# A change to a kernel

A Trainium2 kernel in raw Bass. Each change is traced through the code before it is run; then its result is given, and at the end why.

## The inputs

From the reference program:

~~~python
D_MODEL = 1024
BATCH = 1
SEQ = 256
DEPTH = 2
DEC_BATCH = 8
DEC_SEQ = 4
PAST_LEN = 256
PAGE_SIZE = 128
HEAD_DIM = 64
H_A = 8
H_B = 8
MIX_W_EVEN = (H_A + H_B) * HEAD_DIM
DIL_PATTERNS = ((128, 1), (512, 4), (2048, 16))
WINDOW_MAX = 2048
DIL_Q_BLOCK = 64
SB_Q_BLOCK = 128
SB_BIAS_INIT = -6.0
H_C = 4
DK_C = 128
DV_C = 128
H_D = 16
P_D = 64
N_D = 64
G_D = 4
D_INNER_D = H_D * P_D
CONV_W = 4
CONV_DIM = D_INNER_D + 2 * G_D * N_D
MIX_W_ODD = H_C * DV_C + D_INNER_D
IN_W_ODD = 2 * H_C * DK_C + 2 * H_C * DV_C + D_INNER_D + CONV_DIM + H_D
CHUNK = 64
D_FF = 2816
N_EXPERTS = 8
TOP_K = 2
D_FF_E = 3584
N_EVEN = (DEPTH + 1) // 2
N_ODD = DEPTH // 2
EPS = 1e-6
kernel_name = 'hybrid_dilated_stickbreak_hgrn2_mamba2_step'
~~~

The reference program's inputs, by name, type and shape:

~~~text
x_prompt: float32 [1, 256, 1024]
x_sample: float32 [8, 4, 1024]
cache_win_k: float32 [8, 1, 256, 8, 64]
cache_win_v: float32 [8, 1, 256, 8, 64]
cache_sb_k: float32 [20, 1, 128, 8, 64]
cache_sb_v: float32 [20, 1, 128, 8, 64]
page_table: int32 [8, 2]
state_hgrn: float32 [8, 1, 4, 128, 128]
state_ssm: float32 [8, 1, 16, 64, 64]
state_conv: float32 [8, 1, 3, 1536]
norm_mix_even: float32 [1, 1024]
w_in_even: float32 [1, 1024, 3072]
w_out_even: float32 [1, 1024, 1024]
sb_bias: float32 [1, 8]
norm_ffn_even: float32 [1, 1024]
w1_ffn: float32 [1, 1024, 2816]
w3_ffn: float32 [1, 1024, 2816]
w2_ffn: float32 [1, 2816, 1024]
norm_mix_odd: float32 [1, 1024]
w_in_odd: float32 [1, 1024, 4624]
hgrn_lb_logits: float32 [2, 512]
hgrn_gain: float32 [1, 512]
conv_w: float32 [1, 4, 1536]
conv_b: float32 [1, 1536]
dt_bias: float32 [1, 16]
a_log: float32 [1, 16]
d_skip: float32 [1, 16]
ssm_gain: float32 [1, 1024]
w_out_odd: float32 [1, 1536, 1024]
norm_ffn_odd: float32 [1, 1024]
w_router: float32 [1, 1024, 8]
we1: float32 [1, 8, 1024, 3584]
we3: float32 [1, 8, 1024, 3584]
we2: float32 [1, 8, 3584, 1024]
norm_final: float32 [1024]
~~~

## The kernel

This version passes the check below. Parts that the changes do not touch are left out, as marked.

~~~python
from contextlib import ExitStack
import concourse.bass as bass
import numpy as np
from concourse import mybir
F32 = mybir.dt.float32
F32R = mybir.dt.float32r
I32 = mybir.dt.int32
ALU = mybir.AluOpType
ACT = mybir.ActivationFunctionType
AX = mybir.AxisListType.X
P = 128
D = 1024
DC = D // P
TP = 256
NB, NT = 8, 4
TS = NB * NT
T = TP + TS
TILES = ((0, P), (P, P), (TP, TS))
# ... lines 19 to 27 left out
NE = 8
FE = 3584
FEC = FE // P
EPS = 1e-6
# ... lines 32 to 35 left out
CAP = 96
# ... lines 37 to 48 left out
VEC = {"norm_mix_even": 0, "norm_ffn_even": 8, "norm_mix_odd": 16, "norm_ffn_odd": 24, "norm_final": 32,
# ... lines 50 to 127 left out
    at, out = 0, {}
# ... lines 129 to 135 left out
    def up(self, by=1):
        self.total += by
        return self.sem, by
    def at(self, n):
        assert self.base + n > 0
        return self.sem, self.base + n
    def all(self):
        return self.sem, self.total
class Kernel:
# ... lines 145 to 150 left out
        self.ps = ctx.enter_context(nc.psum_tensor("ps", [P, 8, 512], F32))
# ... lines 152 to 158 left out
    def sb(self, ctx, name, shape, dt=F32):
        return ctx.enter_context(self.nc.sbuf_tensor(name, shape, dt))
# ... lines 161 to 171 left out
    def count(self, name):
        if name not in self.counts:
            self.counts[name] = Count(self.ctx.enter_context(self.nc.semaphore(name)))
        return self.counts[name]
# ... lines 176 to 179 left out
    def warm(self, pe, bank, times):
        for _ in range(times):
            pe.matmul(self.ps[:, bank, 0:T], self.const("ident"), self.ones_wide[:, :], start=True, stop=True)
    def const(self, name):
        a, b = self.core_at[name]
        return self.core[:, a:b]
# ... lines 186 to 200 left out
    def slot(self, n, how, width):
# ... lines 202 to 204 left out
        if how == "rows":
            return flat[:, 0:width * D].rearrange("p (k n) -> p k n", k=width)
        return flat.rearrange("p (k w n) -> p k w n", k=DC, w=2)
    def stream(self, sp, upto):
        for n in range(self.issued, min(upto, len(self.blocks))):
# ... lines 210 to 214 left out
            if how == "pair":
                for w, name in enumerate(("w1_ffn", "w3_ffn")):
                    part = self.ins[name][0].rearrange("(k p) n -> p k n", p=P)[:, :, 256 * src:256 * src + 256]
                    sp.dma_start(dst[:, :, w, :], part).then_inc(*loaded.up(16))
            else:
                sp.dma_start(dst, src).then_inc(*loaded.up(16))
            self.landed[n] = loaded.sem, loaded.total
            self.issued = n + 1
    def arrived(self, n):
        return self.landed[n]
def stage_load(k, bias, bias8, pages):
    nc, ins = k.nc, k.ins
    START = k.core_at["ones"][1]
    assert k.core_at["ident"] == (0, P) and START == 2 * P
    with ExitStack() as s:
        tok = k.sb(s, "tok", [P, 3, D])
# ... lines 231 to 237 stand in the diff
                sp.dma_start(k.core[:, 0:START], ins["core_tables"][:, 0:START]).then_inc(*const_in.up(16))
                sp.dma_start(tok[:, 0:2, :], ins["x_prompt"][0].rearrange("(t p) d -> p t d", p=P)).then_inc(*x_in.up(16))
                sp.dma_start(tok[0:TS, 2, :], ins["x_sample"].rearrange("b t d -> (b t) d")).then_inc(*x_in.up(16))
                k.stream(sp, 1)
                sp.dma_start(k.core[:, START:], ins["core_tables"][:, START:]).then_inc(*k.count("tables_in").up(16))
                sp.dma_start(k.attn[:, :], ins["attn_tables"]).then_inc(*k.count("tables_in").up(16))
                sp.dma_start(pages[:, :], ins["page_table"].rearrange("b j -> (b j)").unsqueeze(0)).then_inc(*k.count("pages_in").up(16))
                sp.dma_start(bias8[:, :], ins["sb_bias"].rearrange("a h -> h a")).then_inc(*k.count("bias_in").up(16))
                sp.dma_start(bias[:, :], ins["sb_bias"].broadcast_to([P, 8])).then_inc(*k.count("bias_in").up(16))
            @block.scalar
# ... lines 248 to 256 stand in the diff
                for _ in range(WARM):
                    pe.matmul(k.ps[:, 6, 0:T], k.ones_wide[:, 0:P], k.ones_wide[:, :], start=True, stop=True)
                pe.wait_ge(*const_in.at(16))
# ... lines 260 to 267 stand in the diff
                        mm = pe.transpose(k.ps[:, 1 + c % 4, a:a + n], tok[0:n, i, P * c:P * c + P], ident[0:n, 0:n])
# ... lines 269 to 284 stand in the diff
    def square(self, act, c):
        act.activation(self.k.act[:, c, :], self.k.residual[:, c, :], ACT.Square).then_inc(*self.squared.up())
    def sum(self, pe, c):
        pe.wait_ge(*self.squared.at(c + 1))
        pe.matmul(self.k.ps[:, 0, 0:T], self.k.const("ones"), self.k.act[:, c, :], start=c == 0, stop=c == DC - 1)
    def sums(self, pe):
        for c in range(DC):
            self.sum(pe, c)
# ... lines 293 to 298 stand in the diff
    def roots(self, act, split=None):
# ... lines 300 to 309 stand in the diff
                    split.round_pieces(act, c)
                act.wait_ge(*self.normed.at(c + 1))
                act.copy(self.parts[0][:, c, :], self.k.act[:, c, :]).then_inc(*self.rounded.up())
    def apply(self, dve):
        k, parts = self.k, self.parts
# ... lines 315 to 322 stand in the diff
                                     ALU.mult, ALU.mult).then_inc(*self.normed.up())
            if parts and c >= 1:
                take_rest(c - 1)
        if parts:
            take_rest(DC - 1)
    def await_chunk(self, pe, c):
        pe.wait_ge(*(self.rest if self.parts else self.normed).at(c + 1))
def parts_of(k, s, tag, chunks):
    return [k.sb(s, f"x{n}{tag}", [P, chunks, T], F32R) for n in ("_hi", "_lo")]
class Joined:
    def __init__(self, *bufs):
        self.bufs = list(bufs)
    def __getitem__(self, at):
        p, c, cols = at
        for buf in self.bufs:
# ... lines 338 to 349 left out
        at = slice(2 * n, 2 * n + 2)
# ... lines 351 to 356 left out
class GroupNorm:
    def __init__(self, k, x, rs):
        self.k, self.x, self.rs = k, x, rs
        self.rooted, self.scaled = k.count("root"), k.count("out")
    def roots(self, act):
        act.activation(self.rs, self.rs, ACT.Ln).then_inc(*self.rooted.up())
        act.wait_ge(*self.rooted.at(1))
        act.activation(self.rs, self.rs, ACT.Exp, scale=-0.5).then_inc(*self.rooted.up())
    def scale(self, dve, j):
# ... lines 366 to 368 left out
class Split:
# ... lines 370 to 377 left out
    def start(self):
        for h, (n, _, _, _) in enumerate(self.halves):
# ... lines 380 to 391 left out
    def start_products(self, pe, norm, x, tiles, done):
        self.k.warm(pe, 7, 6)
        pe.wait_ge(*norm.mean.at(1))
# ... lines 395 to 401 left out
        for h in range(2):
            pe.wait_ge(*self.lo_done.at(h + 1))
            for n, (out, _, lo) in enumerate(tiles[h]):
# ... lines 405 to 414 left out
        n, first, raw, _ = self.halves[h]
# ... lines 416 to 426 left out
    def products(self, pe, out, h, cols, rows, x, first, last, source=None):
        hi, lo = self.view(self.hi, h), self.view(self.lo, h)
        for c, r in enumerate(rows):
# ... lines 430 to 434 left out
        for c, r in enumerate(rows):
            mm = pe.matmul(out, lo[:, c, cols], x[0][:, r, :], start=False, stop=last and c == len(rows) - 1)
        return mm
def gemm(k, tag, first, widths, x, copy_out, by_vector=False, upto=None, load_more=None, gain=None):
    done, out = k.count("product_done"), (k.count("even_out"), k.count("odd_out"))
    halves = [(first + n, j == 0, k.slot(first + n, "cols", w)[:, :, 256 * j:256 * j + 256], (DC, 256))
              for n, w in enumerate(widths) for j in range(w // 256)]
    chunks = 2 * len(halves)
    with ExitStack() as s:
        sp_ = Split(k, s, tag, halves, lambda h: done.at(2 * h + 2), pieces=gain is not None)
        norm = Norm(k, s, gain, x) if gain else None
        source = None if norm else x
        x = x if norm else x.parts
        squares = Squares(k)
# ... lines 449 to 503 left out
class RouterHead:
# ... lines 505 to 513 left out
        self.junk = work[:, 512:1024]
        self.gain, self.gains_in = k.const("head_pair"), k.count("x_in")
        at = k.core_at["ssd_past"][0]
# ... lines 517 to 522 left out
    def load(self, sp):
        k = self.k
        sp.dma_start(self.wr, k.ins["w_router"][0].rearrange("(c p) e -> p c e", p=P)).then_inc(*self.wr_in.up(16))
        sp.dma_start(self.gain, k.ins["norm_ffn_odd"][0].unsqueeze(0).broadcast_to([P, D])).then_inc(*self.gains_in.up(16))
        sp.dma_start(self.last_gain, k.ins["norm_final"].unsqueeze(0).broadcast_to([P, D])).then_inc(*self.gains_in.up(16))
# ... lines 528 to 534 left out
    def weigh(self, dve):
        gain = self.k.vec[:, VEC["norm_ffn_odd"]:VEC["norm_ffn_odd"] + DC].unsqueeze(2).broadcast_to([P, DC, NE])
# ... lines 537 to 539 left out
        dve.tensor_tensor(self.wr, self.wr, gain, ALU.mult).then_inc(*self.weighted.up())
# ... lines 541 to 577 left out
    def square(self, act, i, u):
        n = TILES[i][1]
        return act.activation(self.junk[0:n, :], self.turned_at(i, u), ACT.Square, accum_out=self.sums[0:n, u, i:i + 1])
    def take(self, act):
# ... lines 582 to 585 left out
        squared = self.k.count("squared")
        for u in range(2):
            act.wait_ge(*self.turned.at(u + 1))
            for i in range(3 - u):
                if u or i:
                    act.wait_ge(*squared.at(3 * u + i))
                self.square(act, i, u).then_inc(*squared.up())
# ... lines 593 to 611 left out
def gemm_rows(k, tag, first, total, x, source=None, norm=None, head=None):
# ... lines 613 to 616 left out
    last = len(halves) - 1
    with ExitStack() as s:
# ... lines 619 to 623 left out
        squares = Squares(k)
        with k.stage() as block:
# ... lines 626 to 665 left out
            def _(dve):
# ... lines 667 to 675 left out
                for m in range(DC):
                    dve.wait_ge(*half_done.at(last + m + 1))
# ... lines 678 to 700 left out
def stage_attention(k, qkv, v_tokens, k_tokens, keys, bias, bias8, pages):
# ... lines 702 to 705 left out
    with ExitStack() as s:
# ... lines 707 to 724 left out
        scored, taken, z_ready, exped, shifted, weighed, turned, copied, mixed, out = (k.count(n) for n in (
# ... lines 726 to 732 left out
        vals_in, pages_in, bias_in, biased, zeroed = (k.count(n) for n in ("vals_in", "pages_in", "bias_in", "row_bias", "zeroed"))
# ... lines 734 to 737 left out
        with k.stage() as block:
# ... lines 739 to 778 left out
            def _(pe):
                ident = k.const("ident")
# ... lines 781 to 801 left out
                def turn(i):
# ... lines 803 to 806 left out
                    if i >= 1:
                        pe.wait_ge(*copied.at(i))
                    if i >= 3:
                        pe.wait_ge(*copied_late.at(sum(steps[n][1] for n in range(i))))
# ... lines 811 to 817 left out
                def mix(i):
                    m, t, g = steps[i]
                    pe.wait_ge(*copied.at(i + 1))
                    if t:
                        pe.wait_ge(*copied_late.at(sum(steps[n][1] for n in range(i + 1))))
                    if i >= 1:
                        pe.wait_ge(*out.at(i))
                    for kt, j in [(kt, j) for pair in ((0, 2), (1, 3)) for kt in range(t + 1) for j in pair]:
                        h, r = 2 * (4 * m + 2 * g + j % 2) + j // 2, HD * (j // 2)
                        mm = pe.matmul(k.ps[r:r + HD, 4, P * (j % 2):P * (j % 2) + P],
                                       v_tokens[:, kt, HD * h:HD * h + HD], probT[:, kt, j, :], start=kt == 0, stop=kt == t,
                                       skip_group_check=True)
# ... lines 830 to 863 left out
                def mix_s(u):
# ... lines 865 to 868 left out
                    pe.matmul(k.ps[:, 7, :], probTs[0:TS, 2, :], v_tokens[0:TS, 2, at:at + 512], start=True, stop=False,
                              skip_group_check=True)
# ... lines 871 to 1060 left out
            def _(act):
# ... lines 1062 to 1088 left out
                def exps(i):
# ... lines 1090 to 1094 left out
                    if m == 0:
                        if i >= 2:
                            act.wait_ge(*turned.at(i - 1))
                        for j in range(4):
                            ins = act.activation(prob[:, i % 2, j, 0:W], z[:, i % 2, j, 0:W], ACT.Exp, bias=stat[:, i % 2, j:j + 1],
                                                 accum_out=stat[:, i % 2, 4 + j:5 + j])
                        ins.then_inc(*exped.up())
                    else:
# ... lines 1103 to 1107 left out
                        act.activation(ss, ss, ACT.Ln, bias=1.0).then_inc(*exped.up())
                def stick(i):
                    if i < N_STEPS and steps[i][0] == 1:
                        W = P * (steps[i][1] + 1)
                        act.wait_ge(*shifted.at(i - first_new_key + 1))
                        act.activation(prob[:, i % 2, :, 0:W], z[:, i % 2, :, 0:W], ACT.Exp).then_inc(*weighed.up())
                def take_turned(i):
# ... lines 1115 to 1117 left out
                    act.copy(probT[:, 0, :, :], k.ps[:, 2, :].rearrange("p (h n) -> p h n", h=4)).then_inc(*copied.up())
# ... lines 1119 to 1123 left out
                def exps_s(u):
# ... lines 1125 to 1127 left out
                    if u < 2:
                        act.activation(probs[:, :], zs[:, :], ACT.Exp, bias=stats[:, 0:1], accum_out=stats[:, 1:2]).then_inc(*exped_s.up())
                    else:
                        then(act.activation(softs[:, :], zs[:, :], ACT.Abs))
                        then(act.activation(softs[:, :], softs[:, :], ACT.Exp, scale=-1.0))
                        act.activation(softs[:, :], softs[:, :], ACT.Ln, bias=1.0).then_inc(*exped_s.up())
                def stick_s(u):
                    if u >= 2:
                        act.wait_ge(*shifted_s.at(u - 1))
                        act.activation(probs[:, :], zs[:, :], ACT.Exp).then_inc(*weighed_s.up())
# ... lines 1138 to 1175 left out
def stage_ffn_up(k, x, hidden_hi, hidden_lo):
    first = 8
    pair_done, gated, made, rounded, rest = (k.count(n) for n in ("pair_done", "gated", "hidden_made", "rounded", "rest"))
# ... lines 1179 to 1181 left out
    with ExitStack() as s:
# ... lines 1183 to 1186 left out
        with k.stage() as block:
# ... lines 1188 to 1213 left out
            def _(act):
                norm.roots(act, sp_)
                for m in range(FC):
# ... lines 1217 to 1219 left out
                    act.activation(gate[m % 2][:, :], k.ps[:, 2 * (m % 4), 0:T], ACT.Silu).then_inc(*gated.up())
# ... lines 1221 to 1224 left out
            def _(dve):
# ... lines 1226 to 1231 left out
                for m in range(FC):
# ... lines 1233 to 1237 left out
                    dve.wait_ge(*gated.at(m + 1))
# ... lines 1239 to 1245 left out
def stage_in_odd(k, x, proj, conv_in, conv_in_s, dt, xc, hg, dta, par):
# ... lines 1247 to 1268 left out
    with ExitStack() as s:
# ... lines 1270 to 1274 left out
        with k.stage() as block:
# ... lines 1276 to 1328 left out
            def _(act):
# ... lines 1330 to 1332 left out
                def tap(c):
                    act.activation(outs(c), conv_in_s[:, c, :, 0:NT], ACT.Identity, scale=w(0, c), bias=bias(c)).then_inc(*first_tap.up())
                    act.activation(outp(c), conv_in[:, c, 0:TP], ACT.Identity, scale=w(0, c), bias=bias(c)).then_inc(*first_tap.up())
# ... lines 1336 to 1338 left out
                def extra(g):
                    if g == 3:
                        act.wait_ge(*lb_max.at(1))
                        act.activation(lb[:, 4:12], lb[:, 4:12], ACT.Exp).then_inc(*lb_exp.up())
                        act.wait_ge(*par_in.at(48))
                        act.activation(par[:, 3:4], par[:, 1:2], ACT.Exp).then_inc(*a_ready.up())
# ... lines 1345 to 1352 left out
                    if g == 8:
# ... lines 1354 to 1356 left out
                        act.activation(u[:, :], u[:, :], ACT.Ln, bias=1.0).then_inc(*log_ready.up())
                    if g == 9:
                        await_chunks(act, range(F_, F_ + 4))
                        act.activation(keep, f, ACT.Sigmoid, scale=-1.0).then_inc(*sigmoids.up())
                        act.wait_ge(*sigmoids.at(1))
                        act.activation(f, f, ACT.Sigmoid).then_inc(*sigmoids.up())
                    if g == 12:
                        act.wait_ge(*diffed.at(2))
                        act.activation(wend[:, :], wend[:, :], ACT.Exp).then_inc(*ended.up())
                    if g == 13:
                        act.wait_ge(*forget.at(1))
                        act.activation(f, f, ACT.Ln).then_inc(*logged.up())
# ... lines 1369 to 1383 left out
            def _(dve):
# ... lines 1385 to 1400 left out
                def extra(g):
# ... lines 1402 to 1434 left out
                    if g == 15:
# ... lines 1436 to 1440 left out
                        dve.tensor_copy(dta["last"][:, :, 0:3], conv_in[:, :, TP:TP + 3]).then_inc(*dve_step.up())
                        dve.tensor_copy(dta["last"][:, :, 3:27].rearrange("p c (b r) -> p c b r", r=3), conv_in_s[:, :, :, NT:NT + 3])\
# ... lines 1443 to 1460 left out
def stage_hgrn(k, proj, hg, mixed_out, dt, dta, par):
# ... lines 1462 to 1465 left out
    dtt, at_s, last = dta["tok"], dta["tok_s"], dta["last"]
# ... lines 1467 to 1470 left out
    with ExitStack() as s:
# ... lines 1472 to 1503 left out
        with k.stage() as block:
# ... lines 1505 to 1530 left out
            def _(dve):
# ... lines 1532 to 1542 left out
                def scale(l):
# ... lines 1544 to 1573 left out
                for l in range(7):
# ... lines 1575 to 1577 left out
                    if l == 0:
                        dve.wait_ge(*n_["decays"].at(1))
                        dve.wait_ge(*n_["zeroed"].at(1))
# ... lines 1581 to 1593 left out
                for n, dst in enumerate((prompt_of(rs)[:, 0:512], prompt_of(rs)[:, 512:1024], sample_of(rs))):
                    dve.wait_ge(*n_["sum"].at(n + 1))
                    dve.tensor_scalar(dst, k.ps[:, 3 + n, 0:dst.shape[1]], 1.0 / P, EPS, ALU.mult, ALU.add).then_inc(*n_["mean"].up())
                add_state(6)
                add_state(7)
                dve.wait_ge(*n_["gated"].at(4))
                dve.wait_ge(*n_["root"].at(2))
# ... lines 1601 to 1607 left out
            def _(pool):
                pool.memset(q_own[:, :, :], 0.0).then_inc(*n_["zeroed"].up())
            @block.scalar
            def _(act):
                def level_exp(l):
                    x = X2[l % 2]
                    if levels[l] < 64:
                        act.wait_ge(*n_["diff"].at(2 * l + 2))
                        x = x[:, :, 0:span(levels[l])]
                        act.activation(x, x, ACT.Exp).then_inc(*n_["level_exp"].up())
# ... lines 1618 to 1628 left out
                def scale_state(i):
                    hf, c = i // 4, i % 4
                    for b in range(4 * hf, 4 * hf + 4):
                        last = NT * b + NT - 1
# ... lines 1633 to 1640 left out
                act.activation(eg[:, :, :], g[:, :, TP:T], ACT.Exp).then_inc(*n_["decays"].up())
# ... lines 1642 to 1645 left out
                act.activation(kd[:, :, TP:T], kd[:, :, TP:T], ACT.Exp).then_inc(*n_["exp"].up())
# ... lines 1647 to 1652 left out
                for c in range(4):
                    act.mul(gate[:, c, :], gate[:, c, :], k.vec[:, 48 + c:49 + c]).then_inc(*n_["gated"].up())
# ... lines 1655 to 1678 left out
                for n, dst in enumerate((prompt_of(sq)[:, 0:512], prompt_of(sq)[:, 512:1024], sample_of(sq))):
                    act.wait_ge(*n_["y_dot"].at(n + 1))
                    act.activation(dst, k.ps[:, n, 0:dst.shape[1]], ACT.Square).then_inc(*n_["sq"].up())
                act.wait_ge(*n_["mean"].at(3))
                act.activation(rs[:, :, :], rs[:, :, :], ACT.Ln).then_inc(*n_["root"].up())
                act.wait_ge(*n_["root"].at(1))
                act.activation(rs[:, :, :], rs[:, :, :], ACT.Exp, scale=-0.5).then_inc(*n_["root"].up())
# ... lines 1686 to 1695 left out
            def _(pe):
                ident = k.const("ident")
                tile = lambda x, c, i: x[:, c, P * i:P * i + P]
                def samples_dot(bank, at, x1, x2):
                    for c in range(4):
                        mm = pe.matmul(k.ps[TS * c:TS * c + TS, bank, at:at + P], x1[:, c, TP:T], x2[:, :, TP:T], start=True, stop=True,
                                       skip_group_check=True)
# ... lines 1703 to 1787 left out
                pe.matmul(k.ps[:, 2, 0:P], from_state[:, :], ident, start=False, stop=True).then_inc(*n_["y_dot"].up())
                sq = X2[0]
                for n, src in enumerate((prompt_of(sq)[:, 0:512], prompt_of(sq)[:, 512:1024], sample_of(sq))):
                    pe.wait_ge(*n_["sq"].at(n + 1))
                    pe.matmul(k.ps[:, 3 + n, 0:src.shape[1]], k.const("ones"), src, start=True, stop=True).then_inc(*n_["sum"].up())
                state_samples(6)
                state_samples(7)
                pe.wait_ge(*n_["mean"].at(3))
# ... lines 1796 to 1801 left out
                for m, src in enumerate((dta["acum"], dt, dta["wend"])):
                    for i in range(2):
                        pe.transpose(k.ps[:, 7, 48 * i + 16 * m:48 * i + 16 * m + 16], src[:, P * i:P * i + P], ident[0:HM, 0:HM])
                    for w in range(4):
                        pe.matmul(k.ps[TS * w:TS * w + TS, 7, 96 + 16 * m:112 + 16 * m], src[:, TP:T], ident[0:HM, 0:HM], start=True, stop=True,
                                  skip_group_check=True)
# ... lines 1808 to 1815 left out
def stage_ssd(k, proj, xc, dta, mixed_out, source):
# ... lines 1817 to 1819 left out
    with ExitStack() as s:
# ... lines 1821 to 1858 left out
        with k.stage() as block:
# ... lines 1860 to 1872 left out
            def _(pe):
                ident = k.const("ident")
                def y_prompt(j):
# ... lines 1876 to 1881 left out
                    for u in range(2):
                        mm = pe.matmul(k.ps[half(u), bank, P:TP], xt[:, 1, half(2 * j + u)], m[:, u, TP:TP + P], start=False, stop=True,
                                       skip_group_check=True)
# ... lines 1885 to 1916 left out
                for j in range(8):
                    mm = pe.matmul(k.ps[quarter(j % 4), 0, P * (j // 4):P * (j // 4) + P], xc[:, j, TP:T], ident, start=True, stop=True,
                                   skip_group_check=True)
                mm.then_inc(*n_["tokens_turned"].up())
                pe.wait_ge(*x_taken.at(2))
                for j in range(8):
                    mm = pe.matmul(k.ps[quarter(j % 4), 1, P * (j // 4):P * (j // 4) + P], xc[:, 8 + j // 4, TP:T], ident, start=True, stop=True,
                                   skip_group_check=True)
# ... lines 1925 to 1932 left out
                for q in range(4):
                    for J in range(2):
                        r = half(q // 2)
                        mm = pe.matmul(k.ps[quarter(q), 3 + q // 2, TS * J:TS * J + TS], xc[r, 8 + J, TP:T], xc[r, 10 + J, TP:T], start=True, stop=True,
                                       skip_group_check=True)
# ... lines 1938 to 1981 left out
                for g in range(4):
# ... lines 1983 to 1985 left out
                    mm.then_inc(*n_["sum"].up())
            @block.vector
            def _(dve):
# ... lines 1989 to 2005 left out
                def decay_state(j):
                    at = state[:, :, slot(j), :]
                    last = ebc[:, j, NT - 1:TS:NT].unsqueeze(2).broadcast_to([P, NB, 64])
                    dve.tensor_tensor(at, at, last, ALU.mult).then_inc(*dve_step.up())
# ... lines 2010 to 2028 left out
                for n in range(2):
                    r = half(n)
                    dve.tensor_tensor(gms[r, :, :], k.ps[r, 3 + n, 0:2 * TS].rearrange("p (J t) -> p J t", J=2),
                                      k.const("ssd_past_s")[r, :].unsqueeze(1).broadcast_to([64, 2, TS]), ALU.mult).then_inc(*n_["cb_copied"].up())
                score(1)
                dve.wait_ge(*n_["zeroed"].at(1))
# ... lines 2035 to 2086 left out
                for g in range(4):
                    dve.wait_ge(*n_["sum"].at(g + 1))
                    dve.tensor_scalar(rs[:, g, :], k.ps[:, 1 + g, 0:T], 1.0 / 256, EPS, ALU.mult, ALU.add).then_inc(*n_["mean"].up())
            @block.gpsimd
            def _(pool):
                pool.memset(c_own[:, :, :], 0.0).then_inc(*n_["zeroed"].up())
            @block.scalar
            def _(act):
                def decay(j):
# ... lines 2096 to 2107 left out
                    act.activation(d[:, :, :], d[:, :, :], ACT.Exp, scale=-1.0).then_inc(*n_["exp"].up())
# ... lines 2109 to 2111 left out
                def square(j):
                    act.wait_ge(*n_["scaled"].at(j + 1 + (j >= 4)))
                    act.activation(dta["sq"][:, j, 0:TP], mixed_out[:, first_out + j, 0:TP], ACT.Square).then_inc(*n_["sq"].up())
# ... lines 2115 to 2128 left out
                act.activation(ebc[:, :, :], ebc[:, :, :], ACT.Exp).then_inc(*n_["ebc_exp"].up())
                act.wait_ge(*diff_s.at(1))
                act.activation(decs[:, :, :, :], decs[:, :, :, :], ACT.Exp, scale=-1.0).then_inc(*exp_s.up())
# ... lines 2132 to 2151 left out
                act.activation(dta["sq"][:, 0:8, TP:T], mixed_out[:, first_out:first_out + 8, TP:T], ACT.Square).then_inc(*n_["sq"].up())
# ... lines 2153 to 2166 left out
    at = r % DOWN_SLOTS
# ... lines 2168 to 2174 left out
def stage_experts(k, moe, head):
    UP, DOWN = 32, 14
# ... lines 2177 to 2181 left out
    with ExitStack() as s:
# ... lines 2183 to 2186 left out
        tail = k.sb(s, "tail_rows", [TS, D])
        stat = k.sb(s, "row_stat", [P, 3, 2])
        tok = k.sb(s, "xn_tokens", [P, 3, D])
        rows = [head.rows[0], head.rows[1], tail[:, :]]
        first = [tok[0:n, i, :] for i, (_, n) in enumerate(TILES)]
        slots = k.sb(s, "slots", [P, CAP])
        at_first = k.sb(s, "at_first", [P, 3, CAP])
        rstd = k.sb(s, "rstd_tokens", [P, 3])
# ... lines 2195 to 2210 left out
        at_slot = spare[:, D:D + 768].rearrange("p (u i s) -> p u i s", u=2, i=3)
        token_home = spare[:, D + 768:D + 768 + 12 * GROUPS].rearrange("p (u i n) -> p u i n", u=2, i=3)
# ... lines 2213 to 2215 left out
        head.junk = spare[:, 800:800 + 512]
        k.pad_to(s, k.up_at)
        up_ring = moe["up_ring"] = k.sb(s, "up_ring", [P, UP_SLOTS, UP_COLS])
        down_ring = moe["down_ring"] = k.sb(s, "down_ring", [P, DOWN_SLOTS, 2 * D])
        second = [up_ring[0:n, i, 0:D] for i, (_, n) in enumerate(TILES)]
# ... lines 2221 to 2225 left out
        vals_in, rows_in, added, squared, ready, rooted, done, stored = (k.count(x) for x in (
            "vals_in", "rows_in", "residual_added", "squared", "mean", "root", "normed", "stored"))
        summed, copied, averaged, inverted, exp_in, exped, ranked, counted, slotted, found = (k.count(x) for x in (
            "summed", "copied", "scaled", "weighed", "diff", "exped", "ranked", "past_placed", "slotted", "found"))
        half_x, tabled, xn_made, dve_step = (k.count(x) for x in ("placed", "taps", "tokens_copied", "dve_step"))
        cleared, zeros_in, diagonal, spread, own_made, combined = (k.count(x) for x in (
            "zeroed", "kv_stored", "turned_s", "mixed_s", "masked_s", "mixed"))
        def n_before_last(eng):
            return eng.value_load(table[0:1, ITEMS + 1:ITEMS + 2], min_val=NE - 1, max_val=MAX_ITEMS - 1)
        def homes_of(i):
            n = TILES[i][1]
# ... lines 2237 to 2239 left out
        with k.stage() as block:
            xn_in = stored.at(48)
            @block.sync
            def _(sp):
                def free_up(i, b):
                    sp.wait_ge(up_used, i * UP + (b - UP_SLOTS + 2))
                def free_down(i, r):
                    sp.wait_ge(down_used, i * DOWN + (r + 1))
# ... lines 2248 to 2251 left out
                def downs(i, e, blocks):
                    for r in blocks:
                        free_down(i, r)
                        load_down(k, sp, moe, e, r)
# ... lines 2256 to 2261 left out
                late = range(DOWN_SLOTS, DOWN)
# ... lines 2263 to 2271 left out
                e_next = expert(1)
                starts_of_next(0, e_next, range(1))
                downs(0, e, late)
                starts_of_next(0, e_next, range(1, UP_SLOTS))
                last = n_before_last(sp)
                with sp.Fori(1, last) as i:
                    e, e_next = expert(i), expert(i + 1)
                    ups(i, e, range(UP_SLOTS, UP))
                    downs(i, e, range(DOWN_SLOTS))
                    starts_of_next(i, e_next, range(1))
                    downs(i, e, late)
                    starts_of_next(i, e_next, range(1, UP_SLOTS))
                def take_rows(u, dst, landed):
                    for i, (a, n) in enumerate(TILES):
# ... lines 2286 to 2294 stand in the diff
                    sp.wait_ge(*done.at(i + 1))
                    dst = k.outs[0][0, a:a + n, :] if i < 2 else k.outs[1].rearrange("b t d -> (b t) d")
                    sp.dma_start(dst, rows[i]).then_inc(*stored.up(16))
                sp.wait_ge(*stored.at(96))
            @block.gpsimd
            def _(pool):
                pool.sem_inc(up_used, 1)
                pool.sem_inc(down_used, DOWN_SLOTS)
                pool.sem_inc(silu_done, 1)
                pool.sem_inc(mult_done, 1)
                pool.sem_inc(hid_turned, 1)
                pool.wait_ge(*tabled.at(1))
                last = n_before_last(pool)
                with pool.Fori(0, last) as i:
# ... lines 2309 to 2323 left out
            def _(pe):
                def item(i, opening=False):
                    pe.wait_ge(xg_ready, i + 1)
                    for n in range(2):
                        for w in range(2):
                            pe.wait_ge(mult_done if w else silu_done, i * 2 + (n + 1))
                            for c in range(DC):
# ... lines 2331 to 2333 left out
                                for g in range(3):
                                    for q in range(4):
                                        mm = pe.matmul(k.ps[32 * q:32 * q + 32, 3 * w + g, 0:FW], xg[:, c, g, :], block_of[:, q, :],
                                                       start=c == 0, stop=c == DC - 1, skip_group_check=True)
# ... lines 2338 to 2343 left out
                    for r in range(DOWN):
# ... lines 2345 to 2348 left out
                        for j in range(2):
                            for g in range(3):
                                for q in range(4):
                                    mm = pe.matmul(k.ps[32 * q:32 * q + 32, 6 + g // 2, 256 * (g % 2):256 * (g % 2) + 256],
                                                   hidT[:, 2 * r + j, g, :], block_of[:, j, 256 * q:256 * q + 256],
                                                   start=r == 0 and j == 0 and g != 1, stop=r == DOWN - 1 and j == 1, skip_group_check=True)
# ... lines 2355 to 2362 left out
                def spread_homes():
                    pe.wait_ge(*diagonal.at(2))
                    for i, (_, n) in enumerate(TILES):
                        mm = pe.matmul(homes_of(i), k.const("ones")[0:n, :], at_slot[0:n, :, i, 0:n], start=i != 1, stop=True, skip_group_check=True)
                    mm.then_inc(*spread.up())
                def combine():
                    pe.wait_ge(*own_made.at(6))
                    pe.wait_ge(y_copied, last + 1)
                    pe.wait_ge(item_taken, last + 2)
                    for i, (a, n) in enumerate(TILES):
# ... lines 2373 to 2379 left out
                for i in range(3):
                    for e in range(i + 1):
                        mm = pe.matmul(k.ps[:, 1, NE * i:NE * i + NE], k.const("ones") if e < i else k.const("before"), chosen[:, e, :],
                                       start=e == 0, stop=e == i)
                mm.then_inc(*ranked.up())
                for i in range(3):
                    mm = pe.matmul(k.ps[:, 7, 32:32 + NE], k.const("ones"), chosen[:, i, :], start=i == 0, stop=i == 2)
                mm.then_inc(*counted.up())
                k.warm(pe, 2, 2)
                pe.wait_ge(*slotted.at(3))
                for g in range(3):
                    for i, (_, n) in enumerate(TILES):
                        if g == 0 and i != 1:
                            pe.wait_ge(*copied.at(3 + i // 2))
                        by_quarter = rows[i][0:n, :].rearrange("p (c q r) -> p q c r", c=DC, q=4)
                        for q in range(4):
                            out = k.ps[32 * q:32 * q + 32, (0, 2, 3)[g], 0:256].rearrange("p (c r) -> p c r", c=DC)
                            mm = pe.matmul(out, at_first[0:n, i, GROUP * g:GROUP * g + GROUP], by_quarter[:, q, :, :],
                                           start=i == 0, stop=i == 2, skip_group_check=True)
# ... lines 2399 to 2403 left out
                last = n_before_last(pe)
                with pe.Fori(NE - 2, last) as i:
                    item(i)
                item(last)
                combine()
            @block.vector
            def _(dve):
# ... lines 2411 to 2418 left out
                ones = k.ones_wide[:, 0:CAP]
                then(dve.tensor_tensor_scan(slots[:, :], ones, ones, 0.0, ALU.mult, ALU.add))
# ... lines 2421 to 2427 left out
                for i in range(3):
                    dve.tensor_scalar(at_first[:, i, :], slots[:, :], spot0[:, i:i + 1], rstd[:, i:i + 1], ALU.is_equal, ALU.mult)                       .then_inc(*slotted.up())
# ... lines 2430 to 2472 left out
                for i, (_, n) in enumerate(TILES):
                    for q in range(4):
                        quarter = lambda a: a.rearrange("p (c q r) -> p q c r", c=DC, q=4)[:, q, :, :]
                        dve.scalar_tensor_tensor(tok[0:n, i, 256 * q:256 * q + 256].rearrange("p (c r) -> p c r", c=DC), quarter(rows[i][0:n, :]),
                                                 rstd[0:n, i:i + 1], quarter(head.gain[0:n, :]), ALU.mult, ALU.mult).then_inc(*xn_made.up())
# ... lines 2478 to 2491 left out
                ident = k.const("ident").unsqueeze(1).broadcast_to([P, 3, P])
                dve.tensor_tensor(at_slot[:, 0, :, :], ident, home[:, 1, :].unsqueeze(2).broadcast_to([P, 3, P]), ALU.mult).then_inc(*diagonal.up())
                dve.tensor_tensor(at_slot[:, 1, :, :], ident, moe["gate"][:, 1, :].unsqueeze(2).broadcast_to([P, 3, P]), ALU.mult).then_inc(*diagonal.up())
# ... lines 2495 to 2514 left out
                last = n_before_last(dve)
# ... lines 2516 to 2537 left out
                def mean(j):
                    n = TILES[j][1]
                    dve.wait_ge(*squared.at(j + 1))
                    dve.tensor_scalar(stat[0:n, j, 0:1], stat[0:n, j, 0:1], 1.0 / D, EPS, ALU.mult, ALU.add).then_inc(*ready.up())
                def scale(j):
# ... lines 2543 to 2556 left out
            def _(act):
                head.square(act, 2, 1).then_inc(*summed.up())
                act.copy(tail[:, 0:512], head.turned_at(2, 0)).then_inc(*copied.up())
                act.wait_ge(*averaged.at(1))
                act.activation(rstd[:, :], rstd[:, :], ACT.Ln).then_inc(*inverted.up())
                act.wait_ge(*inverted.at(1))
                act.activation(rstd[:, :], rstd[:, :], ACT.Exp, scale=-0.5).then_inc(*inverted.up())
                for i in range(3):
                    act.copy(rows[i][:, 512:D], head.turned_at(i, 1)).then_inc(*copied.up())
                act.wait_ge(*exp_in.at(1))
                act.activation(gate[:, :, :], gate[:, :, :], ACT.Exp).then_inc(*exped.up())
                for i, (a, n) in enumerate(TILES):
                    act.wait_ge(*xn_made.at(4 * i + 4))
                    act.dma_start(moe["xn_dram"].ap()[a:a + n, :], tok[0:n, i, :]).then_inc(*stored.up(16))
# ... lines 2571 to 2579 left out
                def copy_y(i):
                    act.wait_ge(down_used, i * DOWN + (DOWN + DOWN_SLOTS))
                    act.copy(y[:, 0:2, :], k.ps[:, 6, :].rearrange("p (g d) -> p g d", g=2)).then_inc(y_copied, 1)
                    act.copy(y[:, 2, :], k.ps[:, 7, 0:256]).then_inc(item_taken, 1)
                last = n_before_last(act)
# ... lines 2585 to 2591 left out
                def square(j):
                    n = TILES[j][1]
                    act.wait_ge(*added.at(6 + j + 1))
                    act.activation(first[j], rows[j], ACT.Square, accum_out=stat[0:n, j, 0:1]).then_inc(*squared.up())
                def root(j):
                    n = TILES[j][1]
                    act.wait_ge(*ready.at(j + 1))
                    act.activation(stat[0:n, j, 1:2], stat[0:n, j, 0:1], ACT.Ln).then_inc(*rooted.up())
                    act.wait_ge(*rooted.at(2 * j + 1))
                    act.activation(stat[0:n, j, 1:2], stat[0:n, j, 1:2], ACT.Exp, scale=-0.5).then_inc(*rooted.up())
# ... lines 2602 to 2696 left out
~~~

## The check

Each version is built for the chip and then run in the instruction-level simulator with its race detector on. The run must end, and the outputs must be finite and agree with the reference within bounds. A version can fail by a data race, a semaphore race, a deadlock, NaN or inf, wrong values, a read of memory that it has not written, or a refusal by the build. The simulator fills memory that was never written with NaN and refuses most reads of bytes that still belong to an earlier tile. The race detector takes semaphore waits and drains, with what follows from them, as order. Queue order serves between TensorE's matmuls and transposes, except in the row-tile case below; on another engine it does not order a compute instruction's write after an earlier compute instruction's read, whatever the distance. It also counts as data races, when nothing orders them, two engines on one PSUM bank and 32-partition quadrant, reads included; two matmuls from different row tiles of one tiling mode into one bank and quadrant; and two Pool instructions in which different Q7 cores both read or both write the same 16 partitions, the cores being counted from each operand's start partition. A wait on an engine's compute instruction covers its earlier compute instructions. Most reads of SBUF or PSUM bytes last written under another tensor's name are refused, padding included.

## Change 1, to the kernel above

~~~diff
--- before.py
+++ after.py
@@ -231,7 +231,10 @@
         rows = k.sb(s, "rows", [P, P])
         const_in, vec_in, x_in = k.count("const_in"), k.count("vec_in"), k.count("x_in")
         turned, copied = k.count("turned"), k.count("copied")
-        squares = Squares(k)
+        squared, mean, root, diagonal = (k.count(n) for n in ("squared", "mean", "root", "gated"))
+        rstd = k.sb(s, "rstd_tokens_even", [P, 3])
+        diag = k.sb(s, "rstd_diagonal", [P, 3, P])
+        junk = k.act[:, :, :].rearrange("p c t -> p (c t)")
         with k.stage() as block:
             @block.sync
             def _(sp):
@@ -248,9 +251,17 @@
             def _(act):
                 act.dma_start(rows[0:NVEC, :], ins["vectors"]).then_inc(*vec_in.up(16))
                 act.preload_act_table_set(LOG_EXP)
-                for c in range(DC):
-                    act.wait_ge(*copied.at(c + 1))
-                    squares.square(act, c)
+                act.wait_ge(*k.count("zeroed").at(2))
+                act.wait_ge(*x_in.at(32))
+                for i, (_, n) in enumerate(TILES):
+                    if i == 2:
+                        act.wait_ge(*squared.at(1))
+                    act.activation(junk[0:n, D * (i % 2):D * (i % 2) + D], tok[0:n, i, :], ACT.Square, accum_out=rstd[0:n, i:i + 1])\
+                       .then_inc(*squared.up())
+                act.wait_ge(*mean.at(1))
+                act.activation(rstd[:, :], rstd[:, :], ACT.Ln).then_inc(*root.up())
+                act.wait_ge(*root.at(1))
+                act.activation(rstd[:, :], rstd[:, :], ACT.Exp, scale=-0.5).then_inc(*root.up())
             @block.tensor
             def _(pe):
                 pe.wait_ge(*k.count("zeroed").at(1))
@@ -260,8 +271,6 @@
                 ident = k.const("ident")
                 pe.wait_ge(*x_in.at(32))
                 for c in range(DC):
-                    if c >= 2:
-                        squares.sum(pe, c - 2)
                     if c >= 4:
                         pe.wait_ge(*copied.at(c - 3))
                     for i, (a, n) in enumerate(TILES):
@@ -269,16 +278,25 @@
                     mm.then_inc(*turned.up())
                 pe.wait_ge(*vec_in.at(16))
                 pe.transpose(k.ps[:, 5, 0:NVEC], rows[0:NVEC, :], ident[0:NVEC, 0:NVEC]).then_inc(*turned.up())
-                squares.sum(pe, DC - 2)
-                squares.sum(pe, DC - 1)
+                k.warm(pe, 6, 3)
+                pe.wait_ge(*diagonal.at(1))
+                for i, (a, n) in enumerate(TILES):
+                    pe.matmul(k.ps[:, 0, a:a + n], k.const("ones")[0:n, :], diag[0:n, i, 0:n], start=i == 0, stop=True, skip_group_check=True)
             @block.vector
             def _(dve):
                 dve.memset(k.ones_wide[:, :], 1.0).then_inc(*k.count("zeroed").up())
+                dve.memset(rstd[:, :], 0.0).then_inc(*k.count("zeroed").up())
                 for c in range(DC):
                     dve.wait_ge(*turned.at(c + 1))
                     dve.tensor_copy(k.residual[:, c, :], k.ps[:, 1 + c % 4, 0:T]).then_inc(*copied.up())
                 dve.wait_ge(*turned.at(DC + 1))
                 dve.tensor_copy(k.vec[:, :], k.ps[:, 5, 0:NVEC]).then_inc(*copied.up())
+                dve.wait_ge(*squared.at(3))
+                dve.tensor_scalar(rstd[:, :], rstd[:, :], 1.0 / D, EPS, ALU.mult, ALU.add).then_inc(*mean.up())
+                dve.wait_ge(*root.at(2))
+                dve.wait_ge(*const_in.at(16))
+                dve.tensor_tensor(diag[:, :, :], k.const("ident").unsqueeze(1).broadcast_to([P, 3, P]),
+                                  rstd[:, :].unsqueeze(2).broadcast_to([P, 3, P]), ALU.mult).then_inc(*diagonal.up())
 class Squares:
     def __init__(self, k):
         self.k, self.squared = k, k.count("squared")
@@ -293,6 +311,7 @@
 class Norm:
     def __init__(self, k, s, gain, parts=None):
         self.k, self.gain, self.parts = k, gain, parts
+        self.has_root = gain == "norm_mix_even"
         self.rstd = k.sb(s, f"rstd_{gain}", [P, T])
         self.mean, self.root = k.count("mean"), k.count("root")
         self.normed, self.rounded, self.rest = k.count("normed"), k.count("x_rounded"), k.count("x_rest")
@@ -300,10 +319,11 @@
         rstd = self.rstd[:, :]
         if split:
             split.round_pieces(act, 0)
-        act.wait_ge(*self.mean.at(1))
-        act.activation(rstd, rstd, ACT.Ln).then_inc(*self.root.up())
-        act.wait_ge(*self.root.at(1))
-        act.activation(rstd, rstd, ACT.Exp, scale=-0.5).then_inc(*self.root.up())
+        if not self.has_root:
+            act.wait_ge(*self.mean.at(1))
+            act.activation(rstd, rstd, ACT.Ln).then_inc(*self.root.up())
+            act.wait_ge(*self.root.at(1))
+            act.activation(rstd, rstd, ACT.Exp, scale=-0.5).then_inc(*self.root.up())
         if self.parts:
             for c in range(DC):
                 if c:
@@ -315,8 +335,12 @@
         def take_rest(c):
             dve.wait_ge(*self.rounded.at(c + 1))
             dve.tensor_tensor(parts[1][:, c, :], k.act[:, c, :], parts[0][:, c, :].bitcast(F32), ALU.subtract).then_inc(*self.rest.up())
-        dve.tensor_scalar(self.rstd[:, :], k.ps[:, 0, 0:T], 1.0 / D, EPS, ALU.mult, ALU.add).then_inc(*self.mean.up())
-        dve.wait_ge(*self.root.at(2))
+        if self.has_root:
+            dve.tensor_copy(self.rstd[:, :], k.ps[:, 0, 0:T]).then_inc(*self.mean.up())
+            dve.wait_ge(*self.mean.at(1))
+        else:
+            dve.tensor_scalar(self.rstd[:, :], k.ps[:, 0, 0:T], 1.0 / D, EPS, ALU.mult, ALU.add).then_inc(*self.mean.up())
+            dve.wait_ge(*self.root.at(2))
         for c in range(DC):
             g = VEC[self.gain] + c
             dve.scalar_tensor_tensor(k.act[:, c, :], k.residual[:, c, :], k.vec[:, g:g + 1], self.rstd[:, :],
@@ -2286,9 +2310,10 @@
                         sp.dma_start(dst[i], moe["y_dram"].ap()[T * u + a:T * u + a + n, :]).then_inc(*landed.up(16))
                 e = slice(NE - 1, NE)
                 ups(last, e, range(UP_SLOTS, UP))
-                downs(last, e, range(DOWN))
+                downs(last, e, range(DOWN - 2))
                 sp.wait_ge(y_stored, last * 48)
                 take_rows(0, first, vals_in)
+                downs(last, e, range(DOWN - 2, DOWN))
                 sp.wait_ge(up_used, last * UP + (UP + 1))
                 take_rows(1, second, rows_in)
                 for i, (a, n) in enumerate(TILES):
~~~

### Trace

**Step 1. Hunks in order.**
- Load, setup: `Squares` goes. Counts squared, mean, root and diagonal (`"gated"`) come in, with `rstd` [P,3], `diag` [P,3,P] and `junk`, a flat view of `k.act`.
- Load, ScalarE: eight squares of residual chunks become three squares of `tok` rows with `accum_out`, then Ln and Exp on `rstd`.
- Load, TensorE: the `sum` calls go; three warm matmuls (bank 6) and three diagonal matmuls (bank 0) come in.
- Load, VectorE: a memset of `rstd`, a mean step and a diagonal product come in.
- `Norm`: `has_root` for `norm_mix_even`. `roots` skips Ln/Exp; `apply` copies bank 0.
- Experts, SP: the last two down blocks are issued after `take_rows(0, ...)`.

**Step 2. Squares on ScalarE.** `act.wait_ge(*x_in.at(32))` covers both `tok` DMAs, 16 each. For i=0, n=128, the output is junk columns 0:1024. For i=1 it is 1024:2048. For i=2, n=32, it is 0:1024 again, rows 0:32. The flat width is 8*288 = 2304, so 2048 fits. Does i=2 overwrite i=0 without order? `act.wait_ge(*squared.at(1))` stands before it. The i=1 columns are disjoint from both. The accumulator outputs go to three different columns. `junk` is never read for its values in this stage, since the `sum` calls that read `k.act` are gone, and `apply` rewrites each act chunk before using it. The Trainium skill's activation page lists cheap functions as filler in every table set, and Square was already run under this preload.

**Step 3. Is all of `rstd` written before it is read in full?** Tile 2 fills only rows 0:32 of column 2. `dve.memset(rstd[:, :], 0.0)` fills the rest and is the second `zeroed` increment. ScalarE waits `zeroed.at(2)`, which needs both memsets, so the memset cannot land over a sum. TensorE's `zeroed.at(1)` needs `ones_wide`, still the first memset; both increments come from one engine in order. Rows 32:128 of column 2 become 0 + 1e-6, whose Ln is finite and whose root is about 1000. No NaN starts there.

**Step 4. The mean and root chain.** VectorE waits `squared.at(3)`, rewrites `rstd`, and increments mean to 1. ScalarE waits `mean.at(1)`, runs Ln (root 1), waits `root.at(1)`, and runs Exp (root 2). VectorE waits `root.at(2)` before the product. Every in-place read after write has a semaphore, including the memset before the mean step: memset, `zeroed` 2, ScalarE, `squared` 3, VectorE. Does the chain form a cycle? VectorE reaches the squared wait after nine turned waits; TensorE supplies all nine before waiting on `diagonal.at(1)`. ScalarE needs only zeroed, x_in and mean. No cycle.

**Step 5. The diagonal.** `k.const("ident")` is core columns 0:128, within the DMA of 0:START with START 256, and VectorE now waits `const_in.at(16)`. Shapes are [P,1,P] and [P,3,1], both broadcast to [P,3,P]. Both inputs start at partition 0, so the hang condition for different start quadrants is not met. Off-diagonal products are 0 times a finite number. The whole of `diag` is written, and `diagonal.up()` makes 1.

**Step 6. Matmuls into bank 0.** For i=0 the stationary operand is [128,128], moving [128,128], output columns 0:128. For i=1 the output is 128:256. For i=2, K is 32, the moving operand is `diag[0:32, 2, 0:32]` and the output is 256:288. Together these are exactly T = 288 columns. Each output is the sum over k of ones times the diagonal, hence rstd of that token on all 128 partitions. The table `ones` holds unscaled ones, since the old path divided its sum by D afterwards.
Could `start=False` add stale data? The PSUM page says `first_mm` clears bits over the whole bank in the quadrants written; i=0 writes all four. Columns 128:288 then have clear bits, so i=1 and i=2 overwrite. Setting `stop` has no effect on this, and `skip_group_check=True` covers the group check.
Does i=2 make a row tile conflict? It uses the 32-row tile at row 0 after a full 128-row matmul, so these are not two different row tiles of one tiling mode.

**Step 7. Warm matmuls and banks.** `k.warm(pe, 6, 3)` reads ident and `ones_wide`, both waited for by TensorE, and writes bank 6, 288 columns, which no other engine reads here. VectorE may be reading banks 1 to 5 meanwhile. Bank 0 has no other visitor in the stage. The last matmul carries no increment, as the last removed sum did not; the order into the next stage rests on `k.stage()`, whose lines are left out.

**Step 8. `Norm` in the first gemm.** `apply` copies bank 0 columns 0:288 to its own `rstd`, increments mean to 1 and waits for it, so the following `scalar_tensor_tensor` reads landed data. `start_products` still waits `norm.mean.at(1)`, now set by the copy, so TensorE does not overwrite bank 0 before it is read. ScalarE loses waits on mean and root. Its remaining reads of `k.act` stand behind `normed.at(c + 1)`. Does anything printed still wait on root for this gain? Only the skipped branches do. Other gains keep the old path. The value is the same formula, (sum/D + EPS)^-0.5, computed before broadcast rather than after. `x_prompt` and `x_sample` feed both the residual and `tok`, so the sums are of the same data.

**Step 9. Space.** The stage gains 12 + 1536 bytes per partition beside a 12 KiB `tok`, small growth; the total cannot be formed. The new tensor names differ from the printed ones.

**Step 10. SP order in the experts.** Before, down blocks 0 to 13 of the last item preceded the y wait; now blocks 0 to 11 do. Can `sp.wait_ge(y_stored, last * 48)` need blocks 12 and 13? It counts 48 per item for items 0 to last-1. Their copies wait `down_used` at i*DOWN + DOWN + DOWN_SLOTS, and for i = last-1 this is last*14 + DOWN_SLOTS, the initial slots plus all blocks of earlier items. No block of the last item enters. After that, blocks 12 and 13 go out and `up_used` is waited on. No cycle appears.

**Step 11. Does `take_rows(0, ...)` lose a needed order?** It writes `tok` and reads `y_dram`. The waits that now follow it are `down_used` at last*14+13 and +14. The y reads are protected by `y_stored`, which still precedes them. The printed readers of `tok` are the `xn_dram` stores counted to 48 by `xn_in`; the gathers that use them are in left-out lines, but earlier items' stored results follow from those gathers. `take_rows(1, ...)` overwrites the up ring and keeps its `up_used` wait. Down blocks stay in ascending r, so slot use is unchanged.

**Step 12. Weighing.** No fault is found. The riskiest new access is the partial-column accumulation into `rstd` followed by full reads, closed by the memset with `zeroed.at(2)` and by `squared.at(3)`. Next is the three-part write of bank 0, closed by `start=i == 0` clearing all quadrants. Residual doubt lies in left-out users of root and in the stage boundary. The forecast is a pass.

Verdict before the run: it passes the check (chance of passing: 88 in 100).

### Result

The version passed the check.

## Why change 1 passed

A near version deadlocked:

~~~text
DeadlockException: Deadlock detected!
simulate(): machine quiescent with 18 timeline(s) still parked — deadlock:
  core 0 I-1014: parked on SemWait { wait: SyncWait { sync_type: semaphore, id: 96, ant_name: Some("barrier_Pool_Activation_PE_DVE_SP_gather"), wait_mode: sem_ge_imm, wait_value: Some(4), wait_reg: None }, receive_overhead_ns: 8 }
  core 0 I-172: parked on SemWait { wait: SyncWait { sync_type: semaphore, id: 118, ant_name: Some("lo_done"), wait_mode: sem_ge_imm, wait_value: Some(4), wait_reg: None }, receive_overhead_ns: 0 }
[cut]
~~~

From that version to this one:

~~~diff
--- before.py
+++ after.py
@@ -337,6 +337,6 @@
             dve.tensor_tensor(parts[1][:, c, :], k.act[:, c, :], parts[0][:, c, :].bitcast(F32), ALU.subtract).then_inc(*self.rest.up())
         if self.has_root:
-            dve.tensor_copy(self.rstd[:, :], k.ps[:, 0, 0:T]).then_inc(*self.root.up())
-            dve.wait_ge(*self.root.at(1))
+            dve.tensor_copy(self.rstd[:, :], k.ps[:, 0, 0:T]).then_inc(*self.mean.up())
+            dve.wait_ge(*self.mean.at(1))
         else:
             dve.tensor_scalar(self.rstd[:, :], k.ps[:, 0, 0:T], 1.0 / D, EPS, ALU.mult, ALU.add).then_inc(*self.mean.up())
@@ -2311,7 +2311,8 @@
                 e = slice(NE - 1, NE)
                 ups(last, e, range(UP_SLOTS, UP))
-                downs(last, e, range(DOWN))
+                downs(last, e, range(DOWN - 2))
                 sp.wait_ge(y_stored, last * 48)
                 take_rows(0, first, vals_in)
+                downs(last, e, range(DOWN - 2, DOWN))
                 sp.wait_ge(up_used, last * UP + (UP + 1))
                 take_rows(1, second, rows_in)
~~~

The place most easily broken is the handover in `Norm.apply`. With `has_root` true, the old `tensor_scalar`, which raised `mean`, is skipped. `roots` also skips its `mean` wait, but TensorE in `start_products` still executes `pe.wait_ge(*norm.mean.at(1))`. In this version `dve.tensor_copy(self.rstd[:, :], k.ps[:, 0, 0:T]).then_inc(*self.mean.up())` meets that wait, and `dve.wait_ge(*self.mean.at(1))` orders the copy before the reads of `self.rstd`.

The near version raised `root` there and waited for `root` itself. VectorE could go on, but no printed line in that stage raised `mean`, so TensorE could not pass. The printed message shows waits on `lo_done` for 4 and on the barrier gather for 4. The `mean` wait is not in the uncut part, so it is likely one of the 18 parked timelines, with the printed waits downstream of it. The other difference, in the last down blocks, does not touch `mean`.

The deciding rule comes from the code: an increment that moves to another semaphore must still serve every waiter on the old one. The load stage's own chain is closed by `squared.at(3)`, `mean.at(1)`, `root.at(2)` and `diagonal.at(1)`.

The trace in hindsight. Step 8 decided it: it followed `norm.mean.at(1)` in `start_products` to the new copy's increment, the line on which the near version failed. Recounted: 288 columns, nine `turned` waits, 12 + 1536 bytes, and down waits at last*14+13 and +14 all agree with the code. Step 7 rested on the left-out `k.stage()` for the order into the next stage, step 8 on printed uses of `root` alone, and step 11 partly on left-out gathers. The pass settles these doubts for the simulator; a chip run was not run.

To carry over. When a branch replaces the producer of a shared statistic, list every engine that waits on the old semaphore, including waits in other classes such as `start_products`, and check that the new branch still raises that count.
